# A change to a kernel

A Trainium2 kernel in Tile. Each change is traced through the code before it is run; then its result is given, and at the end why.

## The inputs

From the reference program:

~~~python
D_MODEL = 1024
BATCH = 1
SEQ = 512
DEPTH = 2
N_Q_HEADS = 8
N_KV_HEADS = 2
HEAD_DIM = 64
Q_GROUP = N_Q_HEADS // N_KV_HEADS
WINDOW = 128
BLOCK = 128
ROPE_THETA = 500000.0
ROT_DIM = HEAD_DIM // 4
ATTN_WIDTH = N_Q_HEADS * HEAD_DIM
KV_WIDTH = N_KV_HEADS * HEAD_DIM
NEG_INF = -1e30
CONV_WIDTH = D_MODEL // 2
CONV_K = 3
SSM_WIDTH = D_MODEL // 2
SSM_GROUP = 16
SSM_GROUPS = SSM_WIDTH // SSM_GROUP
SSM_STATE = 64
DT_MIN = 1e-3
DT_MAX = 1e-1
N_BRANCH = 3
GATE_WIDTH = N_BRANCH * D_MODEL
FFN_HIDDEN = -(-8 * D_MODEL // (3 * 256)) * 256
NORM_EPS = 1e-6
IN_SIZES = (ATTN_WIDTH, KV_WIDTH, KV_WIDTH, CONV_WIDTH, CONV_WIDTH, CONV_WIDTH, SSM_WIDTH, GATE_WIDTH)
IN_COLS = sum(IN_SIZES)
IN_SPLITS = tuple(int(v) for v in np.cumsum(IN_SIZES)[:-1])
DEPTH_2 = 1
ROPE_THETA_2 = 10000.0
EPS = 1e-6
ATTN_SCALE = HEAD_DIM ** -0.5
Q_BLOCK = 128
DSA_HEADS = 8
DSA_Q_RANK = 256
DSA_KV_RANK = 128
IDX_HEADS = 8
IDX_DIM = 64
DSA_TOPK_MAX = 256
NSA_HEADS = 8
CMP_BLOCK = 32
def setup_inputs(seed=0):
    out = dict(first_inputs(seed))
    for name, value in second_inputs(seed + 1).items():
        if name != "x":
            out[name + "_2"] = value
    return out
def setup_inputs(seed=0):
    import zlib
    import numpy as np
    out = dict(_drawn_inputs(seed))
    spreads = {}
    factors = {'b_gate': 5.421,
     'attn_sinks': 5.668,
     'ssm_a_re': 8.0,
     'ssm_b_re': 3.407,
     'ssm_b_im': 3.439,
     'ssm_c_re': 3.399,
     'ssm_c_im': 3.379,
     'ssm_log_dt': 2.7,
     'norm1_g_2': 3.794,
     'dsa_cq_g_2': 5.085,
     'dsa_ckv_g_2': 8.0,
     'idx_k_ln_g_2': 5.493,
     'idx_k_ln_b_2': 6.147,
     'dsa_qn_g_2': 8.0,
     'dsa_kn_g_2': 8.0,
     'nsa_cmp_pe_2': 8.0,
     'nsa_qn_g_2': 8.0,
     'nsa_kn_g_2': 8.0,
     'norm2_g_2': 8.0,
     'mem_norm_g_2': 8.0,
     'xq_norm_g_2': 8.0,
     'xk_norm_g_2': 8.0,
     'norm3_g_2': 9.64}
    for name, (base, spread) in spreads.items():
        noise = np.random.default_rng([zlib.crc32(name.encode()), seed]).standard_normal(out[name].shape)
        drawn = base * np.exp(spread * noise) if base else spread * noise
        out[name] = __import__('jax').numpy.asarray(drawn.astype(out[name].dtype))
    for name, factor in factors.items():
        out[name] = (out[name] * factor).astype(out[name].dtype)
    return out
~~~

## The kernel

This version passes the check below. Parts that the changes do not touch are left out, as marked.

~~~python
import math
from collections import deque
from contextlib import ExitStack
import numpy as np
import concourse.bass as bass
import concourse.tile as tile
from concourse import mybir
from concourse._compat import with_exitstack
FT = mybir.dt.float32
FR = mybir.dt.float32r
BF = mybir.dt.bfloat16
I32 = mybir.dt.int32
AF = mybir.ActivationFunctionType
OP = mybir.AluOpType
AX = mybir.AxisListType
# ... lines 16 to 21 left out
NEG = -1.0e30
# ... lines 23 to 71 left out
def _cst_layout():
# ... lines 73 to 75 left out
    for name, n in (("ident", 128), ("mask1", 256), ("maskc", 128), ("valid", 4), ("stack", 128),
# ... lines 77 to 81 left out
def _constants():
# ... lines 83 to 88 left out
    put("ident", np.eye(128, dtype=f))
    q = np.arange(128)[:, None]
    j = np.arange(128)[None, :]
    put("mask1", np.concatenate([np.where(j > q, 0.0, NEG), np.where(j <= q, 0.0, NEG)], 1))
    t = np.arange(512).reshape(4, 128).T
    end = np.arange(32) * 16 + 31
    mc = np.where((end[None, None, :] <= t[:, :, None]) & (np.arange(32) < 31), 0.0, NEG)
# ... lines 96 to 124 left out
def _host_pack(x, ins):
# ... lines 126 to 220 left out
    arrays = {
# ... lines 222 to 225 left out
        "sc": np.stack([np.stack([g[n][i].reshape(16, 2, 16, 64).transpose(1, 3, 0, 2).reshape(128, 256)
# ... lines 227 to 231 left out
def _pack_weights(specs, mats, n):
    out = np.zeros((n, 128, 1024), np.float32)
    for i, sp in enumerate(specs):
        for j, (key, k, c) in enumerate(sp):
            out[i, :, j * 128:(j + 1) * 128] = mats[key][k * 128:(k + 1) * 128, c * 128:(c + 1) * 128]
    return out
class _Net:
    RAW, HI, AHEAD = 3, 3, 2
    def __init__(self, ctx, tc, T, nch):
        self.tc, self.nc, self.T, self.nch = tc, tc.nc, T, nch
        nc = self.nc
        P = lambda name, **k: ctx.enter_context(tc.tile_pool(name=name, **k))
        self.big = P("slots", bufs=1)
        self.cp = P("consts", bufs=1)
        self.wp = P("weights", bufs=1)
        self.sp = P("small", bufs=8)
        self.ps = P("psum", bufs=1, space=PSUM)
        self.dr = P("dram", bufs=1, space=DRAM)
        self.free_f, self.free_r = deque(), deque()
        for q, n, dt, nm in ((self.free_f, N_F, FT, "f"), (self.free_r, N_R, FR, "r")):
            for i in range(n):
                s = self.big.tile([128, 512], dt, name=f"{nm}{i}", tag=f"{nm}{i}")
                q.append(s)
        self.low_f, self.low_r = N_F, N_R
        self.specs = []
        self.wi = 0
# ... lines 258 to 270 left out
    def rel(self, *ss):
        for s in ss:
            if isinstance(s, (list, tuple)):
                self.rel(*s)
            else:
                (self.free_r if s.dtype == FR else self.free_f).append(s)
# ... lines 277 to 285 left out
    def small(self, n=8, dt=FT, tag="st", bufs=4):
# ... lines 287 to 290 left out
    def keep(self, shape, dt, name, tag=None):
        t = self.cp.tile(shape, dt, name=name, tag=tag or name)
        return t
# ... lines 294 to 307 left out
    def _split_(self):
# ... lines 309 to 311 left out
        r = self.raw.pop(i)
        n = 512 if i == 0 else 1024
        for c in range(0, 1024, n):
            s = slice(c, c + n)
            self.nc.scalar.activation(h[:, s], r[:, s], AF.Copy)
            self.nc.vector.tensor_tensor(lo[:, s], r[:, s], h.bitcast(FT)[:, s], op=OP.subtract)
        self.hi[i] = (h, lo)
        self.ws += 1
    def wnext(self, spec):
        i = self.wi
        self.specs.append(list(spec))
# ... lines 323 to 328 left out
        self.wi += 1
        return self.hi.pop(i)
# ... lines 331 to 342 left out
    def side(self, g):
        self.sides.append(g)
# ... lines 345 to 351 left out
    def prod(self, key, K, ms, rhs, evac, outer=True, kk=None, N=512):
# ... lines 353 to 361 left out
        ps = {}
        for c0 in range(0, len(seq), 8):
            ch = seq[c0:c0 + 8]
            h, l = self.wnext([(self._key(key, m), k, self._col(key, m)) for k, m in ch])
            for j, (k, m) in enumerate(ch):
# ... lines 367 to 375 left out
                if last:
                    evac(m, ps.pop(m))
            yield
    @staticmethod
    def _key(key, m):
        return key(m)[0] if callable(key) else key
    @staticmethod
    def _col(key, m):
        return key(m)[1] if callable(key) else m
    def split(self, src, g=None):
        nc = self.nc
        h, l = self.rslot(), self.rslot()
        nc.scalar.activation(h, src, AF.Copy, scale=1.0 if g is None else g)
        if g is None:
            nc.vector.tensor_tensor(l, src, h.bitcast(FT), op=OP.subtract)
        else:
            nc.vector.scalar_tensor_tensor(l, src, g, h.bitcast(FT), op0=OP.mult, op1=OP.subtract)
# ... lines 393 to 396 left out
    def c(self, name):
        s, n = _cst_layout()[name]
        return self.cst[:, s:s + n]
    def rsqrt(self, out, ps, n, scale, eps, p=128):
# ... lines 401 to 405 left out
        V = nc.vector
        V.tensor_scalar(a, ps, scale, eps, op0=OP.mult, op1=OP.add)
        V.tensor_scalar(ii, a.bitcast(I32), 1, None, op0=OP.logical_shift_right)
# ... lines 409 to 417 left out
    def tok_sums(self, ps, src, nblk=4):
        for b in range(nblk):
            self.few(ps(b), src[:, b * 128:(b + 1) * 128], self.ones1)
    def bcast(self, r, out, psum, nblk=4, width=None):
        for b in range(nblk):
            self.nc.tensor.transpose(psum[:, b * 128:(b + 1) * 128], r(b), self.ident)
        if out is not None:
            self.nc.scalar.activation(out[:, :nblk * 128], psum[:, :nblk * 128], AF.Copy)
    def heads_back(self, src, t, dst):
        ps = self.sa("pt")
        for n in range(4):
            self.nc.tensor.transpose(ps[:, n * 128:(n + 1) * 128], src[n][:, t * 128:(t + 1) * 128], self.ident)
        self.nc.scalar.activation(dst[0], ps, AF.Copy)
        self.nc.vector.tensor_tensor(dst[1], ps, dst[0].bitcast(FT), op=OP.subtract)
    def parts(self, o, dst, n):
# ... lines 433 to 435 left out
        for t in range(4):
            self.nc.vector.tensor_tensor(dst[t][1][:, c], o[:, t * 128:(t + 1) * 128],
                                         dst[t][0].bitcast(FT)[:, c], op=OP.subtract)
# ... lines 439 to 452 left out
    def norm_fin(self, st):
        st["rs"] = self.slot()
        yield
        ps = self.sb("nsum")
# ... lines 457 to 462 left out
        ps = self.sb("nb")
        self.bcast(lambda b: r[:, b:b + 1].to_broadcast([128, 128]), st["rs"], ps)
    def new_norm(self):
        return {"xg": [None] * 8}
def _gen_mix(N, i, X, st, st2, tab=None):
# ... lines 468 to 474 left out
    V, A, PE = nc.vector, nc.scalar, nc.tensor
# ... lines 476 to 498 left out
        V.tensor_tensor(r, ps, RS, op=OP.mult)
        V.stream_shuffle(s, r, swap)
        V.tensor_tensor(r, r, C, op=OP.mult)
        V.tensor_tensor(s, s, S, op=OP.mult)
        V.tensor_tensor(r, r, s, op=OP.add)
# ... lines 504 to 522 left out
    def ev_c(k, ps):
        m, w = divmod(k, 3)
        t = N.slot()
        V.tensor_tensor(t, ps, RS, op=OP.mult)
        if w == 0:
            cv["cc"] = t
        elif w == 1:
            z = cv.pop("cc")
# ... lines 531 to 536 left out
        else:
            y = cv.pop("y")
# ... lines 539 to 546 left out
    def branch(b, key, y, last=None):
        Y = y
        for m0 in range(0, 8, 2):
            gt = {}
            def ev_g(m, ps):
                z = N.slot()
                V.tensor_tensor(z, ps, RS, op=OP.mult)
                A.activation(z, z, AF.Tanh, bias=hb[:, b * 8 + m:b * 8 + m + 1], scale=0.5)
                gt[m] = z
            def ev_y(m, ps):
                z = gt.pop(m)
# ... lines 558 to 566 left out
            yield from N.prod(("g%d" % b, i), 8, (m0, m0 + 1), xg, ev_g, outer=False)
            if last is not None and m0 == 6:
# ... lines 569 to 571 left out
            yield from N.prod((key, i), 4, (m0, m0 + 1), Y, ev_y, outer=False)
# ... lines 573 to 579 left out
    for r in range(4):
# ... lines 581 to 584 left out
        ys.append(z)
        ysp.append(N.split(z))
    yg = [None] * 4
    def ev_glu(m, ps):
        t = N.slot()
        A.activation(t, ps, AF.Tanh, scale=0.5)
        V.scalar_tensor_tensor(t, t, 1.0, ys[m], op0=OP.add, op1=OP.mult)
        h, l = N.rslot(), N.rslot()
        A.activation(h, t, AF.Copy, scale=0.5)
        V.scalar_tensor_tensor(l, t, 0.5, h.bitcast(FT), op0=OP.mult, op1=OP.subtract)
# ... lines 595 to 605 left out
        V.scalar_tensor_tensor(X[m], ps, 0.5, X[m], op0=OP.mult, op1=OP.add)
# ... lines 607 to 609 left out
def _gen_attn1(N, i, qT, kv, out):
    nc = N.nc
    V, A, PE = nc.vector, nc.scalar, nc.tensor
    yield
    ps = N.sa("vt")
    vt = N.slot()
    for b in range(4):
        PE.transpose(ps[:, b * 128:(b + 1) * 128], kv["vc"][:, b * 128:(b + 1) * 128], N.ident)
    A.activation(vt, ps, AF.Copy)
    N.rel(kv["vc"])
    k = kv["k"]
    yield
    out["o"] = [(N.rslot(), N.rslot()) for _ in range(4)]
    def probs(n, P):
        off = 128 if n == 0 else 0
        den = N.small(32, tag="dn", bufs=2)
        for u in range(2):
            pp = [N.mm("s1").rearrange("p (h k) -> p h k", h=2) for h in range(2)]
            for w in range(2):
# ... lines 629 to 649 stand in the diff
        A.activation(den[:, 16:24], den[:, 8:16], AF.Exp)
        V.tensor_tensor(den[:, 0:8], den[:, 0:8], den[:, 16:24], op=OP.add)
        V.reciprocal(den[:, 24:32], den[:, 0:8])
        for u in range(2):
            for h in range(2):
                j = 24 + 4 * h + 2 * u
                for w in range(2):
                    pv = P[u, h][:, w * 256 + off:w * 256 + 256]
                    V.tensor_scalar(pv, pv, den[:, j + w:j + w + 1], None, op0=OP.mult)
    def values(n, P):
# ... lines 660 to 662 left out
        for s in range(len(bs) + 1):
            if s < len(bs):
                for h in range(2):
                    pt = N.sa("pt")
                    for t in range(4):
                        c = (t % 2) * 256 + bs[s] * 128
                        PE.transpose(pt[:, t * 128:(t + 1) * 128], P[t // 2, h][:, c:c + 128], N.ident)
                    T[s, h] = N.slot()
                    A.activation(T[s, h], pt, AF.Copy)
                if s == len(bs) - 1:
                    N.rel(list(P.values()))
            if s:
                for h in range(2):
                    v0 = (n - 1 + bs[s - 1]) * 128 + 64 * h
                    PE.matmul(o[64 * h:64 * h + 64], vt[:, v0:v0 + 64], T[s - 1, h], start=(s == 1),
# ... lines 678 to 682 left out
    for n in range(5):
        P = {}
        a = probs(n, P) if n < 4 else iter(())
# ... lines 686 to 691 left out
        prev = P
    N.rel(vt, k, qT)
def _ssm_tables(N, i):
    nc = N.nc
    V = nc.vector
# ... lines 697 to 713 left out
        V.tensor_tensor(o, a, b, op=op)
# ... lines 715 to 717 left out
        V.scalar_tensor_tensor(o, a, s, b, op0=op0, op1=op1)
        return o
    def exp(x, out=None):
        x = ts(x, -87.0, 88.0, op0=OP.max, op1=OP.min)
        kf = ts(x, LOG2E, MAGIC, op0=OP.mult, op1=OP.add)
        ts(kf, MAGIC, op0=OP.subtract, out=kf)
# ... lines 724 to 730 left out
        return stt(p, 1.0, k2.bitcast(FT), OP.add, OP.mult, out=out)
    def sincos(x):
        kf = ts(x, 2.0 / math.pi, MAGIC, op0=OP.mult, op1=OP.add)
        ts(kf, MAGIC, op0=OP.subtract, out=kf)
# ... lines 735 to 741 left out
        stt(s, 1.0, r, OP.add, OP.mult, out=s)
# ... lines 743 to 747 left out
        ts(h, MAGIC, MAGIC, op0=OP.add, op1=OP.subtract, out=h)
        odd = stt(h, -2.0, kf, OP.mult, OP.add)
        h2 = ts(h, 0.5, -0.25, op0=OP.mult, op1=OP.add)
        ts(h2, MAGIC, MAGIC, op0=OP.add, op1=OP.subtract, out=h2)
# ... lines 752 to 755 left out
        co = tt(a, b, OP.subtract)
        tt(co, sg, OP.mult, out=co)
        a2, b2 = tt(s, ev, OP.mult), tt(c, odd, OP.mult)
        si = tt(a2, b2, OP.add)
        tt(si, sg, OP.mult, out=si)
# ... lines 761 to 771 left out
    tt(E, co, OP.mult, out=PWr[:, :, 1])
    tt(E, si, OP.mult, out=PWi[:, :, 1])
# ... lines 774 to 777 left out
    tt(d, d2, OP.add, out=d)
# ... lines 779 to 782 left out
    tt(fr, inv, OP.mult, out=fr)
    a, b = tt(ni, lr, OP.mult), tt(nr, li, OP.mult)
    fi = tt(a, b, OP.subtract)
    tt(fi, inv, OP.mult, out=fi)
    def cmul(o, x, y, sh, t1, t2):
        (orr, oi), (xr, xi), (yr, yi) = o, x, y
        V.tensor_tensor(t1, xr, yr, op=OP.mult)
        V.tensor_tensor(t2, xi, yi, op=OP.mult)
        V.tensor_tensor(orr, t1, t2, op=OP.subtract)
        V.tensor_tensor(t1, xr, yi, op=OP.mult)
        V.tensor_tensor(t2, xi, yr, op=OP.mult)
        V.tensor_tensor(oi, t1, t2, op=OP.add)
    th = N.slot()
    tmp = [th[:, 64 * k:64 * k + 64].rearrange("p (a c) -> p a c", a=16) for k in range(2)]
    for lo, n in ((1, 1), (2, 2), (4, 4)):
        bb = lambda a: a[:, :, lo:lo + 1].to_broadcast([128, 16, n])
# ... lines 799 to 809 left out
    fb = lambda a: a[:, :, None].to_broadcast([128, 16, 16])
# ... lines 811 to 814 left out
    for z, b in enumerate((BBr, BBi)):
        t = N.cp.tile([128, 16, 2, 16], FT, tag=f"bbz{z}", name="bbz")
        nc.gpsimd.memset(t, 0.0)
        for h in range(2):
            hs = slice(64 * h, 64 * h + 64)
            V.tensor_copy(t[hs, :, h], v3(b)[hs])
        T["bz"].append(t)
    Cs = N.cp.tile([128, 512], FT, tag="ssmc", name="ssmc")
    nc.sync.dma_start(Cs[:, :256], N.T["sc"][i, 0])
    nc.sync.dma_start(Cs[:, 256:], N.T["sc"][i, 1])
# ... lines 825 to 830 left out
    for _ in range(3):
        a, b = tt(w[0], w[0], OP.mult), tt(w[1], w[1], OP.mult)
        c2 = tt(a, b, OP.subtract)
# ... lines 834 to 836 left out
    Wi = N.cp.tile([128, 16, 64], FT, tag="wi", name="wi")
# ... lines 838 to 843 left out
    while n < 64:
# ... lines 845 to 848 left out
        if n > 1:
# ... lines 850 to 852 left out
            bb = lambda a: a[:, :, n:n + 1].to_broadcast([128, 16, w1])
# ... lines 854 to 859 left out
    N.ssm_t[i] = T
def _gen_ssm(N, i, Ud, Yd, Kd, out):
    nc = N.nc
    V, A, PE, G = nc.vector, nc.scalar, nc.tensor, nc.gpsimd
    while i not in N.ssm_t:
        yield
    T = N.ssm_t.pop(i)
# ... lines 867 to 872 left out
    for r in range(4):
# ... lines 874 to 880 left out
        pw = lambda a, s: a[:, pr, s:s + 8][:, :, :, None].to_broadcast(sh)
        b3 = lambda a: a[:, 64 * r:64 * r + 64].rearrange("p (a c) -> p a c", a=4)[:, :, None, :].to_broadcast(sh)
        c3 = lambda a: a[:, pr][:, :, None, :].to_broadcast(sh)
        Xr, Xi, t1 = N.slot(), N.slot(), N.slot()
        V.tensor_tensor(v4(Xr), pw(PWr, 1), b3(BBr), op=OP.mult)
        V.tensor_tensor(v4(t1), pw(PWi, 1), b3(BBi), op=OP.mult)
        V.tensor_tensor(Xr, Xr, t1, op=OP.subtract)
        V.tensor_tensor(v4(Xi), pw(PWr, 1), b3(BBi), op=OP.mult)
        V.tensor_tensor(v4(t1), pw(PWi, 1), b3(BBr), op=OP.mult)
        V.tensor_tensor(Xi, Xi, t1, op=OP.add)
        yield
        BL = []
        for X in (Xr, Xi):
            ps = N.sb("bl")
            for a in range(4):
                PE.transpose(ps[:, a * 128:(a + 1) * 128], X[:, a * 128:(a + 1) * 128], N.ident)
            b = N.slot()
            A.activation(b, ps, AF.Copy)
            BL.append(b)
# ... lines 900 to 902 left out
        ps = N.sb("v")
        for a in range(4):
            for z in range(2):
                for h in range(2):
                    PE.matmul(ps[64 * h:64 * h + 64, z * 256 + a * 64:z * 256 + a * 64 + 64],
# ... lines 908 to 910 left out
        wb = lambda w: w[:, pr].rearrange("p a k -> p (a k)")[:, None, :].to_broadcast([128, 2, 256])
# ... lines 912 to 914 left out
        V.tensor_tensor(z2(ta), p2, wb(Wr), op=OP.mult)
        V.tensor_tensor(z2(tb), p2, wb(Wi), op=OP.mult)
        V.tensor_tensor(ta[:, :256], ta[:, :256], tb[:, 256:], op=OP.add)
        V.tensor_tensor(ta[:, 256:], ta[:, 256:], tb[:, :256], op=OP.subtract)
        rb = N.slot()
        rv = rb.rearrange("p (z a k) -> p z a k", z=2, a=4)
        for z in range(2):
            V.tensor_copy(rv[:, z], R[:, pr][:, :, None].to_broadcast([128, 4, 64]))
        V.memset(rb.rearrange("p (a k) -> p a k", k=64)[:, :, 0], 0.0)
        V.tensor_tensor_scan(tb, rb, ta, 0.0, op0=OP.mult, op1=OP.add)
        V.tensor_tensor(z2(ta), z2(tb), wb(Wr), op=OP.mult)
        V.tensor_tensor(z2(rb), z2(tb), wb(Wi), op=OP.mult)
        av, bv = [q.rearrange("p (z a k) -> p z a k", z=2, a=4) for q in (ta, rb)]
        Ss = [N.slot(), N.slot()]
        for z in range(2):
            G.memset(Ss[z], 0.0)
            sv = Ss[z].rearrange("p (a h k) -> p a h k", a=4, h=2)
            for h in range(2):
                hs = slice(64 * h, 64 * h + 64)
                V.tensor_tensor(sv[hs, :, h, 1:], av[hs, z, :, :63], bv[hs, 1 - z, :, :63],
                                op=OP.add if z else OP.subtract)
# ... lines 936 to 938 left out
        V.tensor_tensor(v4(CLr), pw(PWr, 0), c3(Cr), op=OP.mult)
        V.tensor_tensor(v4(t1), pw(PWi, 0), c3(Ci), op=OP.mult)
        V.tensor_tensor(CLr, CLr, t1, op=OP.subtract)
        V.tensor_tensor(v4(CLi), pw(PWr, 0), c3(Ci), op=OP.mult)
        V.tensor_tensor(v4(t1), pw(PWi, 0), c3(Cr), op=OP.mult)
        V.scalar_tensor_tensor(CLi, CLi, -1.0, t1, op0=OP.mult, op1=OP.subtract)
        N.rel(t1)
        Tz = [N.slot(), N.slot()]
        G.memset(Tz[0], 0.0)
        G.memset(Tz[1], 0.0)
        ps = N.sb("k")
        for a in range(4):
            for z, CL in enumerate((CLr, CLi)):
                PE.matmul(ps[32 * a:32 * a + 32, :128], T["bz"][z][:, 4 * r + a].rearrange("p h c -> p (h c)"),
# ... lines 953 to 966 left out
        ps = N.sb("y")
# ... lines 968 to 970 left out
        for a in range(4):
            c = slice(a * 128, (a + 1) * 128)
            for z, CL in enumerate((CLr, CLi)):
                PE.matmul(ps[:, c], CL[:, c], Ss[z][:, c], start=False, stop=(z == 1), skip_group_check=True)
# ... lines 975 to 988 left out
def _gen_ffn(N, i, X, st, st2, g_next, norm_add):
    nc = N.nc
    V, A = nc.vector, nc.scalar
# ... lines 992 to 995 left out
    for p, js in enumerate(parts):
        a = {}
        hold = {}
        def ev(k, ps):
# ... lines 1000 to 1005 left out
            else:
                s = hold.pop(j)
# ... lines 1008 to 1026 left out
        N.rel([a[j] for j in js])
def _gen_att2(N, X, st, st2, gg, mem=None):
    nc = N.nc
    V, A, PE, G = nc.vector, nc.scalar, nc.tensor, nc.gpsimd
# ... lines 1031 to 1033 left out
    rows = N.keep([128, 32], FT, "rows")
# ... lines 1035 to 1039 left out
    b4 = lambda a, n: a[:, :, None].to_broadcast([128, 4, n])
    v4 = lambda a: a.rearrange("p (b c) -> p b c", b=4)
    def norms():
        yield
        ps = N.sb("nsum")
        for k, key in enumerate(("acc", "acc2")):
            N.tok_sums(lambda b: ps[:, 4 * k + b:4 * k + b + 1], st[key])
            N.rel(st[key])
# ... lines 1048 to 1050 left out
        V.tensor_tensor(s2, s2, rf, op=OP.mult)
        N.rsqrt(r1, s2, 4, 1.0 / D, EPS)
        V.tensor_tensor(s1, rf, r1, op=OP.mult)
        V.tensor_tensor(s1q, s1, s1, op=OP.mult)
        yield
        ps = N.sb("nb")
        N.bcast(lambda b: s1[:, b:b + 1].to_broadcast([128, 128]), S1, ps)
# ... lines 1058 to 1061 left out
    def residual():
# ... lines 1063 to 1065 left out
        ps = N.sb("nb")
        RF = N.slot()
        N.bcast(lambda b: rf[:, b:b + 1].to_broadcast([128, 128]), RF, ps)
# ... lines 1069 to 1086 left out
        V.tensor_tensor(q, q, s, op=OP.add)
# ... lines 1088 to 1105 left out
    def latents():
        kx = lat["kx"]
        ps = N.sb("ls")
# ... lines 1109 to 1115 left out
        for b in range(4):
            PE.transpose(kt[:, b * 96:(b + 1) * 96], kx[:96, b * 128:(b + 1) * 128], N.ident[:96, :96])
# ... lines 1118 to 1123 left out
        V.tensor_reduce(m4[:, 0:4], kt[:, :, 0:64], axis=AX.X, op=OP.add)
        V.tensor_scalar(m4[:, 4:8], m4[:, 0:4], 1.0 / 64, None, op0=OP.mult)
        V.tensor_tensor(dv, kt[:, :, 0:64], b4(m4[:, 4:8], 64), op=OP.subtract)
        tk = N.keep([128, 4, 32], FT, "gates", "bbi")
# ... lines 1128 to 1131 left out
        V.tensor_reduce(m4[:, 0:4], qv, axis=AX.X, op=OP.add)
# ... lines 1133 to 1136 left out
        V.tensor_tensor(r3, r3, s1[:, None, :].to_broadcast([128, 3, 4]), op=OP.mult)
        V.tensor_tensor(r2[:, 0:4], rcq, rcq, op=OP.mult)
        V.tensor_tensor(r2[:, 4:8], rkv, rkv, op=OP.mult)
        V.tensor_tensor(q.rearrange("p (b h c) -> p b h c", b=4, h=2),
                        dv[:, :, None, :].to_broadcast([128, 4, 2, 64]),
                        rki[:, :, None, None].to_broadcast([128, 4, 2, 64]), op=OP.mult)
        V.scalar_tensor_tensor(tk[:, :, 0:8], tk[:, :, 0:8], 512.0 ** -0.5, b4(rcq, 8), op0=OP.mult, op1=OP.mult)
        A.activation(tk[:, :, 8:32], tk[:, :, 8:32], AF.Tanh, scale=0.5)
# ... lines 1145 to 1147 left out
        ps = N.sb("kb")
        for b in range(4):
            PE.transpose(ps[:, b * 128:(b + 1) * 128], q[:, b * 128:(b + 1) * 128], N.ident)
        A.activation(d, ps, AF.Identity, bias=N.v("ln_b"), scale=N.v("ln_g"))
# ... lines 1152 to 1155 left out
    rqn = N.keep([128, 4, 4, 2], FT, "rqn")
    rqd = N.keep([128, 4, 4, 2], FT, "rqd")
    hs_ps = {}
    def head_sums(key, t, sq, k=4):
        if t == 0:
            hs_ps[key] = N.sa("hs")
        for b in range(4):
            c = (b * k + t) * 2
            N.few(hs_ps[key][:, c:c + 2], sq[:, b * 128:(b + 1) * 128], half2)
        N.rel(sq)
    def fold(out, src, n, div, row, rowq, mul):
        a = N.small(n, tag="fo", bufs=2)
        v, bc = v4, lambda x: b4(x, n // 4)
        V.scalar_tensor_tensor(v(a), v(src), 1.0 / div, bc(rowq), op0=OP.mult, op1=OP.mult)
        N.rsqrt(out, a, n, 1.0, EPS)
        V.scalar_tensor_tensor(v(out), v(out), mul, bc(row), op0=OP.mult, op1=OP.mult)
    def ev_q(key, dst, rr, g, row, rowq):
        def ev(m, ps):
            x, sq = fetch(ps), square(ps)
            dst[m] = rope(x, g)
# ... lines 1176 to 1182 stand in the diff
        qi[m] = rope(x)
        N.rel(x)
    kk, vt = {}, {}
    krow = N.keep([128, 16], FT, "krow")
    def ev_k(m, ps):
        x, sq = fetch(ps), square(ps)
        kk[m] = rope(x, ("nk1", "nk2")[m])
        N.rel(x)
        head_sums("k", m, sq, 2)
        if m == 1:
            N.side(k_norm())
    def k_norm():
        fold(krow, hs_ps.pop("k")[:, :16], 16, 64, s1, s1q, 1.0)
        yield
        for m in range(2):
            ps = N.sb("kb")
            rv = krow.rearrange("p (b k h) -> p b k h", k=2, h=2)
            for b in range(4):
                for h in range(2):
                    PE.matmul(ps[64 * h:64 * h + 64, b * 128:(b + 1) * 128],
                              rv[:, b, m, h:h + 1].to_broadcast([128, 64]), N.ident, start=True, stop=True,
# ... lines 1204 to 1206 left out
    def values():
        ps = [N.mm("vv"), N.mm("vv")]
        for c in range(2):
            h, l = N.wnext([((nm, 2), k, 0) for k in range(4 * c, 4 * c + 4) for nm in ("vs", "vw")])
            for j in range(4):
                k = 4 * c + j
                wh, wl = h[:, j * 256:(j + 1) * 256], l[:, j * 256:(j + 1) * 256]
                for b in range(4):
# ... lines 1215 to 1217 left out
                    PE.matmul(p, xh, wh, start=first, stop=False, skip_group_check=True)
                    PE.matmul(p, xl, wh, start=False, stop=False, skip_group_check=True)
                    PE.matmul(p, xh, wl, start=False, stop=(k == 7), skip_group_check=True)
            yield
        for z in range(2):
            t = N.slot()
            V.tensor_tensor(t.rearrange("p (b c) -> p b c", b=2), ps[z].rearrange("p (b c) -> p b c", b=2),
                            s1[:, 2 * z:2 * z + 2][:, :, None].to_broadcast([128, 2, 256]), op=OP.mult)
            vt[z] = t
    def latent_kv():
        h, l = N.wnext([(("ukv", 2), 0, 0)])
        ch, cl = lat[2]
        ps = N.mm("uk")
        for b in range(4):
            c = slice(b * 128, (b + 1) * 128)
            PE.matmul(ps[:, c], ch[:, c], h[:, :128], start=True, stop=False, skip_group_check=True)
            PE.matmul(ps[:, c], cl[:, c], h[:, :128], start=False, stop=False, skip_group_check=True)
            PE.matmul(ps[:, c], ch[:, c], l[:, :128], start=False, stop=True, skip_group_check=True)
# ... lines 1236 to 1242 left out
        V.tensor_reduce(a[:, 0:4], v4(t[:, 256:]), axis=AX.X, op=OP.add)
        V.scalar_tensor_tensor(a[:, 4:8], a[:, 0:4], 1.0 / 64, r2[:, 4:8], op0=OP.mult, op1=OP.mult)
        N.rsqrt(a[:, 0:4], a[:, 4:8], 4, 1.0, EPS)
        V.tensor_tensor(a[:, 0:4], a[:, 0:4], rkv, op=OP.mult)
        V.tensor_tensor(q.rearrange("p (b h c) -> p b h c", b=4, h=2),
                        p4[:, :, None, 0:64].to_broadcast([128, 4, 2, 64]),
                        a[:, 0:4][:, :, None, None].to_broadcast([128, 4, 2, 64]), op=OP.mult)
        yield
        ps = N.sb("kb")
        for b in range(4):
            PE.transpose(ps[:, b * 128:(b + 1) * 128], q[:, b * 128:(b + 1) * 128], N.ident)
# ... lines 1254 to 1259 stand in the diff
            w = N.slot()
            for h in range(2):
                nc.sync.dma_start(w[64 * h:64 * h + 64], N.T["wcmp"][z, :, c])
            ws.append(w)
        return ws
    def ev_cmp(m, ps):
        raw = N.slot()
        V.tensor_tensor(raw, ps, S1, op=OP.mult)
        s, _ = _vec_layout()["pe"]
        kp = [N.slot(), N.slot()]
        for a in range(2):
            pe = N.vec[:, s + m * 32 + a * 16:s + m * 32 + a * 16 + 16][:, None, :].to_broadcast([128, 32, 16])
# ... lines 1272 to 1275 left out
    def compress(z, ws):
        kp = cmp.pop(("kp", z))
        ps = [N.sa("cmp"), N.sa("cmp")]
        for c in range(8):
            for j in range(4):
# ... lines 1281 to 1283 left out
                for h in range(2):
                    hs = slice(64 * h, 64 * h + 64)
                    lhs = kp[a][hs].rearrange("p (n b) -> p n b", b=16)[:, a:, b]
                    PE.matmul(ps[h][32 * j:32 * j + n, :64], lhs, w[hs], start=(c == 0), stop=(c == 7),
                              skip_group_check=True)
            if c % 2:
                yield
        part = N.slot()
        for h in range(2):
            A.activation(part[:, 64 * h:64 * h + 64], ps[h][:, :64], AF.Copy)
        N.rel(kp, ws)
        yield
# ... lines 1296 to 1302 stand in the diff
                A.activation(vb[r, :, t, :], ps[r, :128].rearrange("p (h d) -> p h d", h=2), AF.Copy)
            cmp["v"] = vb
            N.rel(part)
            return
        k = part[:, 128:256]
        A.activation(k, ps[:, :128], AF.Copy)
        sm = N.small(4, tag="cm", bufs=2)
        for h in range(2):
            A.activation(part[:, 256 + 64 * h:320 + 64 * h], k[:, 64 * h:64 * h + 64], AF.Square,
# ... lines 1312 to 1324 left out
        V.tensor_tensor(k, k, sw, op=OP.add)
        yield
        ps = N.sb("ct")
        PE.transpose(ps[:, :32], k[:32], N.ident[:32, :32])
        kc = N.keep([128, 32], FT, "kc")
# ... lines 1330 to 1332 left out
    bias = N.keep([128, 4, 512], BF, "bias", "wr")
    acc = {}
    sel = {0}
    def index():
        tk = lat["tok"]
        V.tensor_copy(bias[:, 0, :128], N.mask1[:, 128:])
        for n in range(1, 4):
            w = (n + 1) * 128
            for t in range(4):
                ps = [N.mm("ix"), N.mm("ix")]
                for h in range(2):
                    hs = slice(64 * h, 64 * h + 64)
                    PE.matmul(ps[h][:, :w], qi[t][hs, n * 128:(n + 1) * 128], lat["ki"][hs, :w], start=True, stop=True)
# ... lines 1346 to 1357 left out
            V.tensor_tensor(acc[n][:, w - 128:w], acc[n][:, w - 128:w], N.c("mask1")[:, 128:], op=OP.add)
        N.rel(qi, lat["ki"])
    def choose():
        for n in range(1, 4):
            a, w = acc[n], (n + 1) * 128
            m8 = N.keep([128, 8], FT, "m8")
# ... lines 1364 to 1367 left out
            V.tensor_scalar(bias[:, n, :w], a[:, :w], -2.0e38, NEG, op0=OP.is_gt, op1=OP.mult)
            sel.add(n)
            N.rel(a)
            yield
    def attend(units, q, k_of, v_of, rr, mask, done, nbr):
        P, PT, OT, den = {}, {}, {}, {}
        ns = len(units)
        for s in range(ns + 2):
            if s < ns:
# ... lines 1377 to 1388 stand in the diff
                PT[s - 1] = []
                for h, p in enumerate(P.pop(s - 1)):
                    pt = N.sa("pt")
                    for b in range(n1 + 1):
                        PE.transpose(pt[:, b * 128:(b + 1) * 128], p[:, b * 128:(b + 1) * 128], N.ident)
                    T = N.slot()
                    if h and nbr == 1:
                        V.tensor_copy(T[:, :w1], pt[:, :w1])
                    else:
                        A.activation(T[:, :w1], pt[:, :w1], AF.Copy)
                    N.rel(p)
                    PT[s - 1].append(T)
            if s >= 2:
# ... lines 1402 to 1405 left out
                for h, T in enumerate(PT.pop(s - 2)):
                    c = (4 * h + t2) * 64 if nbr > 1 else (2 * t2 + h) * 64
                    for b in range(n2 + 1):
                        N.apply_v(o[:, c:c + 64], T[:, b * 128:(b + 1) * 128], v_of(br2, b, h), b == 0, b == n2)
                    N.rel(T)
                if t2 == 3:
                    done(n2, br2, OT.pop((n2, br2)), den.pop((n2, br2)))
            if s < ns:
                if t == 0:
# ... lines 1415 to 1430 stand in the diff
    def put(n, o, f):
        fb = f[:, :, None].to_broadcast([128, 8, 64])
        if n not in Os:
            Os[n] = N.slot()
            V.tensor_tensor(h8(Os[n]), h8(o), fb, op=OP.mult)
        else:
            t = N.slot()
            V.tensor_tensor(h8(t), h8(o), fb, op=OP.mult)
            V.tensor_tensor(Os[n], Os[n], t, op=OP.add)
            N.rel(t)
    gate = lambda n, br: lat["tok"][:, n, 8:32].rearrange("p (h r) -> p h r", r=3)[:, :, br]
    def compressed():
        for n in range(4):
            pp = [N.mm("c0"), N.mm("c1")]
            for t in range(4):
                for h in range(2):
                    hs = slice(64 * h, 64 * h + 64)
                    N.few(pp[h][:, t * 32:t * 32 + 32], qn[t][hs, n * 128:(n + 1) * 128], cmp["k"][hs])
# ... lines 1449 to 1456 stand in the diff
            V.tensor_tensor(p3, p3, N.cst[:, s0:s0 + 32][:, None, :].to_broadcast([128, 8, 32]), op=OP.add)
            V.tensor_reduce(q[:, 0:8], p3, axis=AX.X, op=OP.max)
            V.tensor_tensor(p3, p3, q[:, 0:8][:, :, None].to_broadcast([128, 8, 32]), op=OP.subtract)
            A.activation(p[:, :256], p[:, :256], AF.Exp)
            yield
            V.tensor_reduce(q[:, 8:16], p3, axis=AX.X, op=OP.add)
            V.reciprocal(q[:, 16:24], q[:, 8:16])
            s0 = _cst_layout()["valid"][0] + n
            V.scalar_tensor_tensor(q[:, 16:24], q[:, 16:24], N.cst[:, s0:s0 + 1], gate(n, 0), op0=OP.mult, op1=OP.mult)
            ps = N.sb("cpt")
            for h in range(2):
                PE.transpose(ps[:, h * 128:h * 128 + 128], p[:, h * 128:h * 128 + 128], N.ident)
# ... lines 1469 to 1471 left out
            for h in range(2):
                PE.matmul(ps[:, h * 256:h * 256 + 256], p[:, 256 + h * 128:384 + h * 128],
# ... lines 1474 to 1477 left out
    def nsa_done(n, br, o, q):
        V.reciprocal(q[:, 8:16], q[:, 0:8])
        V.tensor_tensor(q[:, 8:16], q[:, 8:16], gate(n, 1 + br), op=OP.mult)
        put(n, o, q[:, 8:16])
    def dsa_done(n, br, o, q):
        V.reciprocal(q[:, 8:16], q[:, 0:8])
        Od[n] = N.slot()
        V.tensor_tensor(h8(Od[n]), h8(o), q[:, 8:16][:, :, None].to_broadcast([128, 8, 64]), op=OP.mult)
# ... lines 1486 to 1490 left out
        N.rel([src[n] for n in range(4)])
# ... lines 1492 to 1499 left out
    N.run(N.prod(("qn", 2), 8, range(4), xg, ev_q("n", qn, rqn, "nqn", s1, s1q), outer=False))
# ... lines 1501 to 1514 left out
    N.rel(xg, C, S)
    N.drain(ix)
    N.drain(N.side(compress(1, ws)))
    N.drain(*list(N.sides))
    N.side(compressed())
    ch = choose()
    if mem is not None:
        next(mem)
# ... lines 1523 to 1529 stand in the diff
        if mem is not None and k % 4 == 4 - 1:
            next(mem, None)
    if mem is not None:
        for _ in mem:
            N.tick()
    N.drain(*list(N.sides))
    N.rel(qn, kk[0], kk[1], vt[0], vt[1])
    def half_out():
        yield from turn(Os, 4)
        yield from residual()
        yield from N.prod(("wo", 2), None, range(8), O, ev_o1, kk=(4, 5, 6, 7), outer=False)
    def ev_o1(m, ps):
        V.tensor_tensor(X[m], ps, X[m], op=OP.add)
    fill = half_out()
# ... lines 1544 to 1550 stand in the diff
            next(ch, None)
        for _ in range(1):
            next(fill, None)
    N.rel(qd, kk["d"], vt["d"])
    N.run(fill)
    N.drain(*list(N.sides))
    def ev_o(m, ps):
        V.tensor_tensor(X[m], ps, X[m], op=OP.add)
        N.norm_add(st2, m, X[m], N.v("norm2", m))
# ... lines 1560 to 1562 left out
    N.rel([O[k] for k in range(8)])
def _gen_memkv(N, M):
    nc = N.nc
    V, A, PE = nc.vector, nc.scalar, nc.tensor
    raw = []
    for m in range(4):
# ... lines 1569 to 1571 left out
        raw.append(s)
# ... lines 1573 to 1575 left out
    for m in range(8):
        if m % 2 == 0:
            hold.append((N.rslot(), N.rslot()))
# ... lines 1579 to 1582 left out
        A.activation(h, x, AF.Copy, scale=g)
        V.scalar_tensor_tensor(l, x, g, h.bitcast(FT), op0=OP.mult, op1=OP.subtract)
        mp.append((h, l))
# ... lines 1586 to 1593 left out
    ps = N.sb("ms")
# ... lines 1595 to 1603 left out
    ks = [N.keep([128, 512], FT, f"mk{z}", f"bbz{z}") for z in range(2)]
# ... lines 1605 to 1610 left out
        ps = N.sb("ks")
# ... lines 1612 to 1617 left out
    V.tensor_tensor(s2, s2, rm[:, None, :].to_broadcast([128, 4, 2]), op=OP.mult)
    yield
    for t in range(4):
        ps = N.sb("kb")
        N.bcast(lambda b: sm[:, 8 + 2 * t + b:9 + 2 * t + b].to_broadcast([128, 128]), None, ps, nblk=2)
        V.scalar_tensor_tensor(kview(t), kview(t), gq, ps[:, :256], op0=OP.mult, op1=OP.mult)
        yield
    vs = [N.keep([128, 512], FT, "mv0", "ssmc"), N.slot()]
    pv = [N.mm("xv"), N.mm("xv")]
    for c in range(4):
        h, l = N.wnext([(("xv", 2), k, m) for k in (2 * c, 2 * c + 1) for m in range(4)])
        for j in range(2):
            k = 2 * c + j
            wh, wl = h[:, j * 512:(j + 1) * 512], l[:, j * 512:(j + 1) * 512]
            for b in range(2):
                mh, ml = [q[:, b * 128:(b + 1) * 128] for q in mp[k]]
                PE.matmul(pv[b], mh, wh, start=(k == 0), stop=False)
                PE.matmul(pv[b], ml, wh, start=False, stop=False)
                PE.matmul(pv[b], mh, wl, start=False, stop=(k == 7))
        yield
    for b in range(2):
        A.activation(vs[b], pv[b], AF.Copy, scale=rm[:, b:b + 1])
    N.rel(hold)
    M.update(ks=ks, kview=kview, vs=vs)
def _gen_mem2(N, X, st, st2, M):
    nc = N.nc
    V, A, PE = nc.vector, nc.scalar, nc.tensor
# ... lines 1645 to 1647 left out
    rq = N.keep([128, 4, 4], FT, "rxq")
# ... lines 1649 to 1654 left out
        ps = N.sb("qs")
# ... lines 1656 to 1672 left out
    P, PT, OT = {}, {}, {}
    ns = len(units)
    for s in range(ns + 3):
        if s < ns:
            t, n = units[s]
            ps = N.mm("xs")
            PE.matmul(ps[:, :256], qs[t][:, n * 128:(n + 1) * 128], kview(t), start=True, stop=True)
        if 2 <= s < ns + 2:
            p = P.pop(s - 2)
            pt = N.sa("pt")
            for b in range(2):
                PE.transpose(pt[:, b * 128:(b + 1) * 128], p[:, b * 128:(b + 1) * 128], N.ident)
# ... lines 1685 to 1688 left out
        if s >= 3:
            t2, n2 = units[s - 3]
            T = PT.pop(s - 3)
# ... lines 1692 to 1694 left out
            for b in range(2):
                PE.matmul(o[:, n2 * 128:(n2 + 1) * 128], vs[b][:, t2 * 128:(t2 + 1) * 128],
                          T[:, b * 128:(b + 1) * 128], start=(b == 0), stop=(b == 1), skip_group_check=True)
            N.rel(T)
            if n2 == 3:
                A.activation(O[t2][0], o, AF.Copy)
                V.tensor_tensor(O[t2][1], o, O[t2][0].bitcast(FT), op=OP.subtract)
        if s < ns:
            f = N.small(8, tag="xm", bufs=8)
            sc = rq[:, t, n:n + 1]
            V.tensor_reduce(f[:, 0:1], ps[:, :256], axis=AX.X, op=OP.max, negate=True)
            V.tensor_tensor(f[:, 1:2], f[:, 0:1], sc, op=OP.mult)
            p = N.slot()
            A.activation(p[:, :256], ps[:, :256], AF.Exp, bias=f[:, 1:2], scale=sc, accum_out=f[:, 2:3])
            P[s] = p
        if 1 <= s <= ns:
            V.reciprocal(pf[:, 3:4], pf[:, 2:3])
            V.tensor_scalar(P[s - 1][:, :256], P[s - 1][:, :256], pf[:, 3:4], None, op0=OP.mult)
# ... lines 1713 to 1716 left out
        V.tensor_tensor(X[m], ps, X[m], op=OP.add)
# ... lines 1718 to 1720 left out
def _gen_mlp2(N, X, st, out):
    nc = N.nc
    V, A = nc.vector, nc.scalar
# ... lines 1724 to 1749 left out
        N.rel([a[j] for j in js])
@with_exitstack
def tile_two_blocks(ctx: ExitStack, tc: tile.TileContext, T, out, nch, parts=None, dump=None):
    nc = tc.nc
    N = _Net(ctx, tc, T, nch)
    parts = parts or ("mix0", "ffn0", "mix1", "ffn1", "att2", "mem2", "mlp2")
    V, A = nc.vector, nc.scalar
    N.ssm_t = {}
    N.vec = N.keep([128, _vec_layout()["_n"][0]], FT, "vec")
    N.cst = N.keep([128, _cst_layout()["_n"][0]], FT, "cst")
    X = [N.slot() for _ in range(8)]
    nv = 64
    nc.sync.dma_start(N.vec[:, :nv], T["vec"][:, :nv])
    nc.sync.dma_start(X[0], T["xT"][0])
    N.prefetch(1)
    for m in range(1, 8):
        nc.sync.dma_start(X[m], T["xT"][m])
        if m in (2, 5):
            N.prefetch(m)
        if m == 3:
            nc.sync.dma_start(N.vec[:, nv:], T["vec"][:, nv:])
# ... lines 1771 to 1777 stand in the diff
    ps = N.mm("warm")
    for _ in range(16):
        nc.tensor.matmul(ps, wz[:, :128], wz, start=True, stop=True)
    st = N.new_norm()
    def first(m):
        nm = {"mix0": "norm_mix0", "ffn0": "norm_ffn0", "mix1": "norm_mix1", "ffn1": "norm_ffn1",
              "mem2": "norm2", "mlp2": "norm3"}.get(parts[0])
        if nm:
            N.norm_add(st, m, X[m], N.v(nm, m), pool=0 < m < 7)
        else:
            norm_add2(st, m, X[m], None)
    gg = N.keep([128, 8], FT, "gg")
    def norm_add2(st, m, x, _):
        st["xg"][m] = N.split(x, gg[:, m:m + 1])
        for key, g in (("acc", 1.0), ("acc2", N.v("norm_final", m))):
            if key not in st:
                st[key] = N.slot()
                A.activation(st[key], x, AF.Square, scale=g)
            else:
                q = N.slot()
                A.activation(q, x, AF.Square, scale=g)
                V.tensor_tensor(st[key], st[key], q, op=OP.add)
                N.rel(q)
    for m in range(8):
        first(m)
        if m in (0, 2):
            N.presplit(m // 2 + 1)
    tab = None
    if parts[0] in ("mix0", "mix1"):
        tab = _ssm_tables(N, int(parts[0][3]))
# ... lines 1808 to 1814 stand in the diff
            st2 = N.new_norm()
            _gen_mix(N, i, X, st, st2, tab)
            tab = None
            st = st2
        if f"ffn{i}" in parts:
            st2 = N.new_norm()
            if i + 1 < DEPTH and f"mix{i + 1}" in parts:
                N.side(_ssm_tables(N, i + 1))
            if i + 1 < DEPTH:
                _gen_ffn(N, i, X, st, st2, lambda m: N.v(f"norm_mix{i + 1}", m), N.norm_add)
# ... lines 1825 to 1848 left out
    assert N.wi == nch, (N.wi, nch)
# ... lines 1850 to 1870 left out
~~~

## The check

Each version is built for the chip and then run in the instruction-level simulator with its race detector on. The run must end, and the outputs must be finite and agree with the reference within bounds. A version can fail by a data race, a semaphore race, a deadlock, NaN or inf, wrong values, a read of memory that it has not written, or a refusal by the build. The simulator fills memory that was never written with NaN and refuses most reads of bytes that still belong to an earlier tile. Tile gives a tile its slot at its first write; tiles of one tag take their slots in the order in which the code first writes them, while other ready work may be reordered; a deadlock over slots is found when the kernel is built.

## Change 1, to the kernel above

~~~diff
--- before.py
+++ after.py
@@ -629,21 +629,21 @@
                 for h in range(2):
                     hs = slice(64 * h, 64 * h + 64)
                     PE.matmul(pp[h][:, w, off:], qT[2 * u + w][hs, n * 128:(n + 1) * 128],
-                              k[hs, n * 128 - 128 + off:(n + 1) * 128], start=True, stop=False)
-                for h in range(2):
-                    PE.matmul(pp[h][:, w, off:], N.identb, N.mask1[:, off:], start=False, stop=True)
+                              k[hs, n * 128 - 128 + off:(n + 1) * 128], start=True, stop=True)
             for h, ps in enumerate(pp):
                 j = 4 * h + 2 * u
                 q = N.small(8, tag="at")
                 sk = N.v(f"sinks{i}", j, 2)
-                V.tensor_reduce(q[:, 0:2], ps[:, :, off:], axis=AX.X, op=OP.max)
-                V.scalar_tensor_tensor(q[:, 2:4], q[:, 0:2], 0.125, sk, op0=OP.mult, op1=OP.max)
-                V.tensor_scalar(q[:, 4:6], q[:, 2:4], -1.0, None, op0=OP.mult)
-                V.tensor_tensor(den[:, 8 + j:10 + j], sk, q[:, 2:4], op=OP.subtract)
                 Pt = N.slot()
                 Pv = Pt.rearrange("p (h k) -> p h k", h=2)
                 for w in range(2):
-                    A.activation(Pv[:, w, off:], ps[:, w, off:], AF.Exp, bias=q[:, 4 + w:5 + w], scale=0.125,
+                    V.tensor_tensor_reduce(Pv[:, w, off:], ps[:, w, off:], N.mask1[:, off:], 0.125, NEG,
+                                           OP.add, OP.max, q[:, w:w + 1])
+                V.tensor_tensor(q[:, 2:4], q[:, 0:2], sk, op=OP.max)
+                V.tensor_scalar(q[:, 4:6], q[:, 2:4], -1.0, None, op0=OP.mult)
+                V.tensor_tensor(den[:, 8 + j:10 + j], sk, q[:, 2:4], op=OP.subtract)
+                for w in range(2):
+                    A.activation(Pv[:, w, off:], Pv[:, w, off:], AF.Exp, bias=q[:, 4 + w:5 + w],
                                  accum_out=den[:, j + w:j + w + 1])
                 P[u, h] = Pt
                 yield
@@ -1176,7 +1176,7 @@
             N.rel(x)
             head_sums(key, m, sq)
             if m == 3:
-                fold(rr.rearrange("p b t h -> p (b t h)"), hs_ps.pop(key)[:, :32], 32, 64, row, rowq, 0.125)
+                fold(rr.rearrange("p b t h -> p (b t h)"), hs_ps.pop(key)[:, :32], 32, 64, row, rowq, -0.125)
         return ev
     def ev_qi(m, ps):
         x = fetch(ps)
@@ -1254,6 +1254,10 @@
         kk["d"] = rope(ps, "dkn")
         N.rel(q)
     cmp = {}
+    vbm = N.keep([128, 1024], FT, "vbm", "wi")
+    maskw = vbm[:, 512:768].bitcast(BF)
+    G.memset(maskw[:, :384], 0.0)
+    V.tensor_copy(maskw[:, 384:], N.c("mask1")[:, 128:])
     def load_cmp(z):
         ws = []
         for c in range(4):
@@ -1296,7 +1300,7 @@
         ps = N.sb("cs")
         PE.matmul(ps[:, :128], N.c("stack"), part[:, :128], start=True, stop=True)
         if z == 1:
-            vb = N.keep([128, 2, 4, 64], FT, "vb", "wi")
+            vb = vbm[:, :512].rearrange("p (h t d) -> p h t d", h=2, t=4)
             G.memset(vb, 0.0)
             for t in range(4):
                 r = slice(32 * t, 32 * t + 32)
@@ -1377,12 +1381,10 @@
                 n, br, t = units[s]
                 w = (n + 1) * 128
                 ps = [N.mm("sc"), N.mm("sc")]
-                mk, m0 = mask(n)
+                mk = mask(n)
                 for h in range(2):
                     hs = slice(64 * h, 64 * h + 64)
-                    PE.matmul(ps[h][:, :w], q[t][hs, n * 128:(n + 1) * 128], k_of[br][hs, :w], start=True, stop=False)
-                for h in range(2):
-                    PE.matmul(ps[h][:, m0:w], N.identb, mk, start=False, stop=True)
+                    PE.matmul(ps[h][:, :w], q[t][hs, n * 128:(n + 1) * 128], k_of[br][hs, :w], start=True, stop=True)
             if 1 <= s <= ns:
                 n1, _, _ = units[s - 1]
                 w1 = (n1 + 1) * 128
@@ -1415,16 +1417,16 @@
                     den[n, br] = N.small(16, tag="dn", bufs=3)
                 f = N.small(8, tag="sm", bufs=4)
                 sc = rr[:, n, t]
-                for h in range(2):
-                    V.tensor_reduce(f[:, h:h + 1], ps[h][:, :w], axis=AX.X, op=OP.max, negate=True)
-                V.tensor_tensor(f[:, 2:4], f[:, 0:2], sc, op=OP.mult)
                 P[s] = []
                 for h in range(2):
                     p = N.slot()
+                    V.tensor_tensor_reduce(p[:, :w], ps[h][:, :w], mk, sc[:, h:h + 1], -NEG, OP.add, OP.min,
+                                           f[:, h:h + 1])
+                    P[s].append(p)
+                for h, p in enumerate(P[s]):
                     j = 4 * h + t if nbr > 1 else 2 * t + h
-                    A.activation(p[:, :w], ps[h][:, :w], AF.Exp, bias=f[:, 2 + h:3 + h], scale=sc[:, h:h + 1],
+                    A.activation(p[:, :w], p[:, :w], AF.Exp, bias=f[:, h:h + 1], scale=-1.0,
                                  accum_out=den[n, br][:, j:j + 1])
-                    P[s].append(p)
             yield
     h8 = lambda a: a.rearrange("p (h d) -> p h d", h=8)
     Os, Od = {}, {}
@@ -1449,8 +1451,8 @@
             p, q = N.slot(), N.small(24, tag="cp", bufs=2)
             for h in range(2):
                 pv = p[:, h * 128:h * 128 + 128].rearrange("p (t k) -> p t k", t=4)
-                V.tensor_tensor(pv, pp[h][:, :128].rearrange("p (t k) -> p t k", t=4),
-                                rqn[:, n, :, h:h + 1].to_broadcast([128, 4, 32]), op=OP.mult)
+                V.scalar_tensor_tensor(pv, pp[h][:, :128].rearrange("p (t k) -> p t k", t=4), -1.0,
+                                       rqn[:, n, :, h:h + 1].to_broadcast([128, 4, 32]), op0=OP.mult, op1=OP.mult)
             yield
             p3 = p[:, :256].rearrange("p (a k) -> p a k", a=8)
             s0 = _cst_layout()["maskc"][0] + n * 32
@@ -1523,7 +1525,7 @@
     units = [(n, br, t) for n in range(4) for br in range(2) for t in range(4)]
     na = attend(units, qn, [kk[0], kk[1]],
                 lambda br, b, h: vt[b // 2][:, (b % 2) * 256 + br * 128 + 64 * h:(b % 2) * 256 + br * 128 + 64 * h + 64],
-                rqn, lambda n: (N.mask1[:, 128:], n * 128), nsa_done, 2)
+                rqn, lambda n: maskw[:, 384 - 128 * n:], nsa_done, 2)
     for k, _ in enumerate(na):
         N.tick()
         next(ch, None)
@@ -1544,7 +1546,7 @@
     def ahead(n):
         while n not in sel:
             next(ch)
-        return bias[:, n, :(n + 1) * 128], 0
+        return bias[:, n, :(n + 1) * 128]
     for _ in attend([(n, 0, t) for n in range(4) for t in range(4)], qd, [kk["d"]],
                     lambda br, b, h: vt["d"][:, b * 64:b * 64 + 64], rqd, ahead, dsa_done, 1):
         for _ in range(2):
@@ -1771,7 +1773,6 @@
     nc.sync.dma_start(N.cst, T["cst"])
     N.ident = N.c("ident")
     N.ones1 = N.c("ones2")[:, :1]
-    N.identb = N.keep([128, 128], BF, "identb")
     N.mask1 = N.keep([128, 256], BF, "mask1")
     wz = N.keep([128, 512], BF, "warm", "ssmc")
     nc.gpsimd.memset(wz, 0.0)
@@ -1808,7 +1809,6 @@
         with tc.high_priority(offset=-600):
             next(tab)
     V.tensor_tensor(gg, N.v("norm_final", 0, 8), N.v("norm1", 0, 8), op=OP.mult)
-    V.tensor_copy(N.identb, N.ident)
     V.tensor_copy(N.mask1, N.c("mask1"))
     for i in range(DEPTH):
         if f"mix{i}" in parts:
~~~

### Trace

1. The hunks, in order.
 - `probs`: the two `N.identb` mask matmuls go and QK closes with `stop=True`. `tensor_tensor_reduce` reads PSUM `ps` and bf16 `N.mask1`, and writes slot `Pt` and `q[:, w]`. Exp then runs in place on `Pt`.
 - `ev_q`: the multiplier for `rqn` and `rqd` becomes -0.125.
 - Before `load_cmp`: `vbm` [128, 1024] fp32 under tag `wi`, with a bf16 view `maskw`, written by Pool and Vector.
 - `compress`: `vb` becomes a view of `vbm[:, :512]`.
 - `attend` start: the mask matmuls go, and `mask(n)` returns one AP.
 - `attend` tail: multiply, mask and min in one Vector op, then Exp in place with scale -1.
 - `compressed`: an extra factor of -1.0.
 - The NSA lambda and `ahead` return full-width masks.
 - `N.identb` loses its allocation and its copy.

2. PSUM groups in `probs`. For each w and h, one matmul writes `pp[h][:, w, off:]`, 256 columns, or 128 when n = 0. Before, `start=True, stop=False` was followed by an accumulating mask matmul. Could two start flags in one bank harm each other? w = 0 and w = 1 share a bank. The second start clears the bank's written-bits but not its data, and nothing accumulates afterwards. This is looser than before.

3. Values in `probs`. The call passes scale 0.125, initial value NEG, op0 add and op1 max. Read as out = (in0 + in1)·0.125 with a running max, unmasked entries hold 0.125·s and masked ones about -1.25e29. If the scale came before the add, masked entries would be about -1e30, with the same result here. q[:, 0:2] is already scaled, so the plain `OP.max` with `sk` equals the old `mult 0.125, max`. Exp drops `scale=0.125`, which matches the scaled input. At n = 0, off = 128: `mask1[:, 128:]` has 128 columns, as do `Pv[:, w, 128:]` and the `ps` slice. At n = 1 and n = 3, off = 0 and all are 256 wide. Every row has its diagonal open, so the max is a real score.

4. Unwritten columns at n = 0. `Pt` columns `w*256 .. +127` stay unwritten by this unit, as before. The normalising pass reads `w * 256 + off:w * 256 + 256`, the written part only. `values` picks columns through `bs`, whose defining lines are left out, and the printed diff does not alter which columns are written. q[:, 0:2] is written as w = 0 and w = 1 before its read, q[:, 4:6] before the Exp.

5. Operand legality of the new reduce. Only in0 is in PSUM; in1 is bf16 in SBUF, output and accumulator are fp32 in SBUF. The Trainium skill (PSUM) allows at most one tensor input from PSUM, so this holds. All start at partition 0, so the quadrant hazard of two SBUF inputs does not arise. In `attend` the scale is `sc[:, h:h+1]`, a [128, 1] fp32 slice of `rr[:, n, t]`, a legal pointer-scalar form. Whether the builder accepts an AP in that argument is not printed.

6. Sign in `attend`. With r > 0, `fold` now stores sc = -0.125·(...). out = (s + mask)·sc is -score for open keys and about +1e30·|sc| for masked ones. op1 `min` with start -NEG = 1e30 yields -max(score). Exp computes exp(-1·out + f) = exp(score - max), with f[:, h] = -max, so the separate multiply into f[:, 2:4] is no longer needed. Masked keys give exp of a hugely negative number, 0. An overflow of 1e30·|sc| would need |sc| above 3e8; `fold` forms it from rsqrt factors with EPS, and the old mask and scale had the same product. No inf follows.

7. Who else reads the negated rows? `rqn` is read in `attend` and `compressed`; the latter multiplies by -1.0 and then by `rqn`, a positive product again, before adding `maskc`. in1 is the broadcast [128, 4, 32], matching `pv` and the PSUM view. `rqd` is passed only to the DSA `attend`. The indexer uses `qi` without these rows. `_gen_mem2` has its own `rq`. The sign is consistent.

8. Widths of `maskw`. `vbm[:, 512:768]` is 256 fp32, or 512 bf16. Columns 0..383 are zero and 384..511 are causal. n = 0: `maskw[:, 384:]` is 128 wide, w = 128. n = 1: from 256, 256 wide. n = 3: from 0, 512 wide, causal part on keys 384..511. This equals the old offset n*128. For DSA, `bias[:, n, :(n+1)*128]` has width w; `index` fills n = 0 and `choose` fills n = 1..3 before `sel.add(n)`, for which `ahead` waits.

9. Does the tag `wi` stall or overlap? `Wi` is [128, 16, 64], 4096 bytes per partition, and `vbm` is 4096 bytes, so there is no growth. `vbm` is first written when `_gen_att2` is entered, earlier than `vb` was. The users of `Wi` in layer 1's SSM stand earlier in the code, so the Pool memset waits on work already issued and no cycle forms. No printed tile takes `wi` afterwards; whether a left-out line does cannot be seen.

10. Initialisation and overlap inside `vbm`. `vb` covers bytes 0..2047, `maskw` 2048..3071; they are disjoint, and the later `G.memset(vb, 0.0)` cannot erase the mask. Both maskw parts are written before the NSA `attend`, by Pool and Vector, in code order ahead of its reads. Tile supplies the waits. `vb[r, :, t, :]` has the same indexing on the rearranged view, and `h` has stride 256 over 512 elements, the old layout. The 2-byte view starts at byte 2048, element aligned.

11. Slot and small-tile lifetimes. `attend` still takes two slots per unit between the same yields; `probs` takes `Pt` slightly earlier within the same span. The in-place Exp on ScalarE follows the Vector write through a tracked dependency. `f` now uses two columns, each written before its bias read. `ps` is read by Vector alone and released earlier than before. All printed uses of `N.identb` are removed; `N.mask1` is still copied before its `probs` and `index` reads.

12. Weighing. No fault is certain on the printed lines. The riskiest new access is the `attend` reduce with a negative pointer scale and `min`; it is closed by `scale=-1.0` with `bias=f[:, h:h+1]`, together with the -1.0 in `compressed`. What remains is the builder's handling of that scale operand and a possible unseen user of `wi` or `identb`. The forecast is a pass.

Verdict before the run: it passes the check (chance of passing: 82 in 100).

### Result

The version passed the check. It also gave the right result on a Trainium2 chip.

## Why change 1 passed

A near version was refused by the build:

~~~text
ValueError: Not enough space for pool "small" with 3.625 kb per partition, max_allocated=0 in MemoryType.SB. There was 2.8125 kb per partition left
  Pool allocated at kernel.py:243
  line 1867, in kernel: specs = tile_two_blocks(tc, T, out, _N_CHUNKS)
~~~

From that version to this one:

~~~diff
--- before.py
+++ after.py
@@ -1255,4 +1255,8 @@
         N.rel(q)
     cmp = {}
+    vbm = N.keep([128, 1024], FT, "vbm", "wi")
+    maskw = vbm[:, 512:768].bitcast(BF)
+    G.memset(maskw[:, :384], 0.0)
+    V.tensor_copy(maskw[:, 384:], N.c("mask1")[:, 128:])
     def load_cmp(z):
         ws = []
@@ -1297,5 +1301,5 @@
         PE.matmul(ps[:, :128], N.c("stack"), part[:, :128], start=True, stop=True)
         if z == 1:
-            vb = N.keep([128, 2, 4, 64], FT, "vb", "wi")
+            vb = vbm[:, :512].rearrange("p (h t d) -> p h t d", h=2, t=4)
             G.memset(vb, 0.0)
             for t in range(4):
@@ -1522,5 +1526,5 @@
     na = attend(units, qn, [kk[0], kk[1]],
                 lambda br, b, h: vt[b // 2][:, (b % 2) * 256 + br * 128 + 64 * h:(b % 2) * 256 + br * 128 + 64 * h + 64],
-                rqn, lambda n: N.maskw[:, 384 - 128 * n:], nsa_done, 2)
+                rqn, lambda n: maskw[:, 384 - 128 * n:], nsa_done, 2)
     for k, _ in enumerate(na):
         N.tick()
@@ -1770,7 +1774,5 @@
     N.ident = N.c("ident")
     N.ones1 = N.c("ones2")[:, :1]
-    N.identb = N.keep([128, 128], BF, "identb")
     N.mask1 = N.keep([128, 256], BF, "mask1")
-    N.maskw = N.keep([128, 512], BF, "maskw")
     wz = N.keep([128, 512], BF, "warm", "ssmc")
     nc.gpsimd.memset(wz, 0.0)
@@ -1808,8 +1810,5 @@
             next(tab)
     V.tensor_tensor(gg, N.v("norm_final", 0, 8), N.v("norm1", 0, 8), op=OP.mult)
-    V.tensor_copy(N.identb, N.ident)
     V.tensor_copy(N.mask1, N.c("mask1"))
-    nc.gpsimd.memset(N.maskw[:, :384], 0.0)
-    V.tensor_copy(N.maskw[:, 384:], N.c("mask1")[:, 128:])
     for i in range(DEPTH):
         if f"mix{i}" in parts:
~~~

The tight place is SBUF space. The pool "small" needs 3.625 kb per partition, and the near version left 2.8125 kb, so it was 0.8125 kb (832 bytes) short.

That version kept `N.identb`, [128, 128] bf16, 256 bytes, and gave `N.maskw`, [128, 512] bf16, its own 1024 bytes. Both lived in the constants pool, reserved ahead of "small". This version drops both, 1280 bytes (1.25 kb). By that count 4.0625 kb is left, 0.4375 kb to spare.

The mask moves to `vbm = N.keep([128, 1024], FT, "vbm", "wi")`. Tiles of one tag share a slot sized to the largest, and `Wi`, [128, 16, 64] fp32, already makes `wi` 4096 bytes, which `vbm` matches. Within it, `vbm[:, :512]` covers bytes 0..2047 and `vbm[:, 512:768].bitcast(BF)` covers 2048..3071, so `G.memset(vb, 0.0)` cannot erase the mask. `vbm` is first written after layer 1's `Wi` stands in the code, so the slot has no cycle.

The values hold because the -0.125 rows meet `scale=-1.0` in `attend` and the extra -1.0 in `compressed`.

The deciding rule is the capacity check in the message, with the tag-sizing rule of Tile.

The trace in hindsight. The forecast was right. Step 9 came closest to the deciding point: `Wi` and `vbm` are both 4096 bytes, so the mask adds nothing to `wi`. It did not link this to the pool "small", nor count the 256 bytes that removing `N.identb` returns. Steps 6 to 8 and 10 close the sign, width and overlap risks. Steps 4 and 9 leaned partly on left-out lines (`bs`, other users of `wi`), and step 5 left the builder's handling of a pointer scale open. The result settles that the build takes that operand and that no hidden user of `wi` or `identb` breaks this version; the chip run was right as well.

To carry over. When a change adds a persistent on-chip constant to a kernel whose pools are nearly full, count its bytes per partition against what remains for the later pools. If it is placed in an existing tag, compare it with the largest tile of that tag and check that views inside the shared tile do not overlap.
